# A change to a kernel

A Trainium2 kernel in raw Bass. Each change is traced through the code before it is run; then its result is given, and at the end why.

## The inputs

From the reference program:

~~~python
D_MODEL = 1024
BATCH = 1
SEQ = 512
DEPTH = 1
MEM_LEN = 256
MLA_HEADS = 8
QK_NOPE = 64
QK_ROPE = 32
V_HEAD = 64
Q_LORA = 256
KV_LORA = 256
ROPE_THETA = 10000.0
Q_BLOCK = 128
S5_GROUP_CH = 16
S5_WIDTH = 512
S5_GROUPS = S5_WIDTH // S5_GROUP_CH
S5_STATE = 64
DT_MIN = 1e-3
DT_MAX = 1e-1
XATTN_HEADS = 4
XATTN_HEAD_DIM = 128
N_EXPERTS = 64
TOP_K = 8
N_EXPERT_GROUPS = 8
TOPK_GROUPS = 4
EXPERT_FF = 256
SHARED_FF = 256
ROUTED_SCALE = 2.5
MOE_BLOCK = 128
LN_EPS = 1e-5
RMS_EPS = 1e-6
DEEPNORM_ALPHA = (2.0 * DEPTH) ** 0.25
DEEPNORM_BETA = (8.0 * DEPTH) ** -0.25
IN_SIZES = (Q_LORA, KV_LORA, QK_ROPE, S5_WIDTH, D_MODEL, D_MODEL)
IN_WIDTH = sum(IN_SIZES)
IN_OFFSETS = tuple(int(v) for v in np.cumsum(IN_SIZES)[:-1])
_first_inputs = first_inputs
_narrow_inputs = first_inputs
D_MIX = D_MODEL
D_A = D_MIX // 2
D_B = D_MIX - D_A
HEAD_DIM = 64
H_A = D_A // HEAD_DIM
H_B = D_B // HEAD_DIM
N_KV = 2
GQA = H_B // N_KV
D_KV = N_KV * HEAD_DIM
CHUNK = 128
N_GATES = 3
def setup_inputs(seed=0):
    out = dict(first_inputs(seed))
    for name, value in second_inputs(seed + 1).items():
        if name != "x":
            out[name + "_2"] = value
    return out
def setup_inputs(seed=0):
    import zlib
    import numpy as np
    out = dict(_drawn_inputs(seed))
    spreads = {}
    factors = {}
    for name, (base, spread) in spreads.items():
        noise = np.random.default_rng([zlib.crc32(name.encode()), seed]).standard_normal(out[name].shape)
        drawn = base * np.exp(spread * noise) if base else spread * noise
        out[name] = __import__('jax').numpy.asarray(drawn.astype(out[name].dtype))
    for name, factor in factors.items():
        out[name] = (out[name] * factor).astype(out[name].dtype)
    return out
~~~

## The kernel

This version passes the check below. Parts that the changes do not touch are left out, as marked.

~~~python
from contextlib import ExitStack
import numpy as np
import concourse.bass as bass
from concourse import mybir
F32 = mybir.dt.float32
I32 = mybir.dt.int32
U32 = mybir.dt.uint32
ALU = mybir.AluOpType
ACT = mybir.ActivationFunctionType
AX = mybir.AxisListType.X
P = 128
T = 512
NT = T // P
D = 1024
KD = D // P
NMEM = 256
H1, NOPE, ROPE = 8, 64, 32
# ... lines 18 to 72 left out
class Plan:
    def __init__(self, order, banks):
        self.n, self.read, self.by, self.where, self.before = {}, {}, {}, {}, {}
# ... lines 76 to 78 left out
        turn = {}
        last_s5 = max(k for k, tile in enumerate(order) if tile[0] == "s5y")
        for k, (name, i, by) in enumerate(order):
            key = (name, i)
            assert key not in self.n, key
            self.n[key] = k + 1
            count[by] += 1
            self.read[key] = count[by]
            self.by[key] = by
            if name in OWN_BANKS:
                pool = OWN_BANKS[name]
                bank = pool[turn.get(name, 0) % len(pool)]
                turn[name] = turn.get(name, 0) + 1
            else:
                bank = at % (banks if k > last_s5 else banks - 1)
                at += 1
            self.where[key] = bank
            self.before[key] = last.get(bank)
            last[bank] = key
        self.total = len(order)
        self.order = order
    def last_before(self, name, bank):
        n = self.n[name, 0]
        return [(w, i) for w, i, _ in self.order[:n - 1] if self.where[w, i] == bank][-1]
    def full(self, name, i):
# ... lines 104 to 111 stand in the diff
    def s5_in(i):
        add("s5r", i, "dve")
        add("s5i", i, "dve")
    def s5_out(i):
        if i % 4 == 3:
            add("s5y", i // 4, "dve")
    for i in range(4):
        add("u", i, "act")
    for t in range(NT):
        add("hqkv", t, "act")
        s5_in(t)
    s5_out(0)
    add("krope", 0, "dve")
    s5_out(1)
    add("gm", GM_FIRST, "act")
    for c in range(4):
        add("hT", c, "act")
    for h in range(H1):
        add("q", h, "dve")
        if h % 3 == 0:
            s5_in(4 + h // 3)
        if h % 3 == 1:
# ... lines 134 to 141 stand in the diff
        if h < H1:
            for qt in range(NT):
# ... lines 144 to 168 stand in the diff
        add("mix", i, "dve")
    for h in range(XH):
        add("kx", h, "act")
    for t in range(2):
        add("vx", t, "act")
    for c in range(KD):
        add("x1T", c, "act" if c % 2 else "dve")
    for h in range(XH):
        add("xq", h, "act")
    for h in range(XH + 2):
        if h < XH:
            for qt in range(NT):
                add("xs", 4 * h + qt, "act")
        if h >= 2:
            add("xo", h - 2, "act")
        if 1 <= h <= XH:
            for qt in range(NT):
                add("xpt", 4 * (h - 1) + qt, "act" if qt % 2 else "dve")
    for i in range(8):
        add("xa", i, "dve")
    for c in range(KD):
        add("x2T", c, "act" if c % 2 else "dve")
    add("lgT", 0, "act")
    add("lg", 0, "act")
    for c in range(2):
# ... lines 194 to 220 left out
    for qt in range(NT):
# ... lines 222 to 224 left out
    for qt in range(NT):
# ... lines 226 to 240 left out
        if 1 <= w <= NW:
            add("pt2", 5 * (w - 1) + 3, "act")
        if w + 1 < NW:
            for m in range(2):
                add("s2", 8 * (w + 1) + m, "dve")
        if w >= 2 and w % 2 == 1:
            add("o2", (w - 3) // 2, "act")
        if 1 <= w <= NW:
            add("pt2", 5 * (w - 1) + 4, "act")
        if w + 1 < NW:
            for m in range(2, 4):
                add("s2", 8 * (w + 1) + m, "dve")
    add("sb", 0, "dve")
    for i in range(6):
        add("wob", i, "dve")
    for i in range(4):
        add("h4T", i, "act")
    for i in range(6, 8):
        add("wob", i, "dve")
    for i in range(4, 8):
        add("h4T", i, "act" if i % 2 else "dve")
    for p in DOWN_PARTS:
        for t in range(2):
            add("fd", 2 * DOWN_PARTS.index(p) + t, "act" if p == "p1" else "dve")
    return o
# ... lines 266 to 281 stand in the diff
    p += [("mix", k, ("mix", 7)) for k in range(8)]
    p += [("kx", h, ("kx", h)) for h in range(4)]
    p += [("vx", k, ("vx", 1)) for k in range(4)]
    p += [("xq", h, ("xq", h)) for h in range(4)]
    p += [("xa", k, ("xa", 7)) for k in range(4)]
    for c in range(2):
        p += [("sg", c, ("sg", c)), ("su", c, ("su", c))]
    n1 = len(p)
    p += [("uv", k, ("uv", 7)) for k in range(8)]
    for what, c0, z in (("zq", 0, 0), ("kc", 0, None), ("zq", 2, 1), ("ksw", 0, 2), ("kc", 1, None)):
        p += [(what, c0, (what, c0))] if z is None else [(what, c0 + j, ("unit", G_UNITS + z)) for j in range(2)]
    p += [("vs", k, ("vs", 3)) for k in range(4)]
    p += [("w1k", k, ("ck", 1)) for k in range(4)]
    p += [("w1v", k, ("ck", 3)) for k in range(4)]
    p += [("woa", k, ("woa", 7)) for k in range(4)]
    p += [("wob", k, ("wob", 7)) for k in range(4)]
    for j in range(FT // 2):
        for n, name in ((2 * j, "fg"), (2 * j + 1, "fu")):
            p += [(name, 2 * j, ("unit", F0 + n)), (name, 2 * j + 1, ("unit", F0 + n))]
    p += [("fd", i, ("ffn", i // 2)) for i in range(FT)]
    p += [("fb", i, ("fd", 2 * DOWN_PARTS.index("p3") + 1)) for i in range(FT // 4 + 1)]
    return p, n1
PANELS, N1 = panel_plan()
def host_stream(w):
    f = np.float32
# ... lines 307 to 330 left out
    for h in range(H1):
# ... lines 332 to 334 left out
    ukv = w_ukv.reshape(256, H1, 128)
# ... lines 336 to 349 left out
    make = {
        "u": lambda i: a_panel(w_in, 544 + i * P), "hqkv": lambda i: two(w_in, i, 0),
        "krope": lambda i: a_panel(krope, 0), "q": lambda i: pair(qh, i, 4), "kn": lambda i: pair(kn, i, 4),
        "v": lambda i: two(vv, 0, 0), "gm": lambda i: a_panel(w_in, gmla0 + i * P),
        "ym": lambda i: pair(w["w_mla_o"][0], i, 2), "gs": lambda i: a_panel(w_in, gs50 + i * P),
# ... lines 355 to 449 left out
def build(nc, a, out, scratch):
    plan = Plan(psum_order(), 8)
    with ExitStack() as ctx:
# ... lines 453 to 457 left out
        def tile(name, i):
            return bank[plan.where[name, i]]
        slab1, slab2, slab3, slab4 = [sb(f"slab{i}", 4096) for i in range(1, 5)]
        slab6, slab7, slab8, slab9 = [sb(f"slab{i}", 2048) for i in range(6, 10)]
# ... lines 462 to 479 left out
        def fm(slab, k, at=0):
            return slab[:, at + k * T:at + (k + 1) * T]
# ... lines 482 to 512 left out
        def probs(v, qt, w=None):
            w = (qt + 1) * P if w is None else w
            at = (v % 2) * 1280 + pofs[qt]
            return work[:, at:at + w]
# ... lines 517 to 519 left out
        merged = slab2
        gm_home = {m: fm(slab9, 3) if m == GM_FIRST else fm(merged, m) for m in range(KD)}
# ... lines 522 to 628 left out
        READ = {p: i for i, p in enumerate(("p2", "p6", "p5 first", "p7", "p5", "p3", "p4"))}
# ... lines 630 to 692 left out
        nmax, rsum, rinv, fac = sm(4), sm(4), sm(4), sm(4)
# ... lines 694 to 702 left out
        psum_full = sem("psum_full")
        act_evac = sem("act_evac")
        dve_evac = sem("dve_evac")
# ... lines 706 to 715 left out
        max_ready, probs_ready = sem("max_ready"), sem("probs_ready")
# ... lines 717 to 744 left out
        sums_ready, t_ready, gate_ready, actf_ready = sem("sums_ready"), sem("t_ready"), sem("gate_ready"), sem("actf_ready")
# ... lines 746 to 873 left out
        def _(pe):
            closed = [0]
            def free(name, i):
                key = plan.before[name, i]
                if key:
                    pe.wait_ge(act_evac if plan.by[key] == "act" else dve_evac, plan.done(*key))
# ... lines 880 to 883 left out
            def evac(name, i):
                pe.wait_ge(act_evac if plan.by[name, i] == "act" else dve_evac, plan.done(name, i))
# ... lines 886 to 905 left out
            def s5_in(i):
                r = slice(32 * (i % 4), 32 * (i % 4) + 32)
                for name, m in (("s5r", b_re), ("s5i", b_im)):
                    product(name, i, [m[r, i // 4, :]], [fm(uT, i // 4)[r, :]])
            def s5_out(i):
                if i % 4 == 0:
                    free("s5y", i // 4)
                pe.wait_ge(s5_x, i + 1)
                r = slice(32 * (i % 4), 32 * (i % 4) + 32)
                dst = tile("s5y", i // 4)[r, :]
                nc.tensor.matmul(dst, c_re[:, i, :], s5xr[i % 2], start=True, stop=False)
                mm = nc.tensor.matmul(dst, c_im[:, i, :], s5xi[i % 2], start=False, stop=True)
                if i % 4 == 3:
                    close(mm, "s5y", i // 4)
                else:
                    mm.then_inc(s5_used, 1)
# ... lines 922 to 962 left out
            for t in range(NT):
# ... lines 964 to 970 left out
                    pe.wait_ge(in_const, 16)
                    evac("u", 3)
                s5_in(t)
            s5_out(0)
            need("krope", 0)
            product("krope", 0, mcols("krope", 0, KD), [fm(xT, k) for k in range(KD)])
            s5_out(1)
            def gm(m):
                need("gm", m)
                product("gm", m, mcols("gm", m, KD), [fm(xT, k) for k in range(KD)])
            gm(GM_FIRST)
            for c in range(4):
                pe.wait_ge(norm_ready, NORM["hq"] + 4)
                turn("hT", c, [hq[:, t, c * P:(c + 1) * P] for t in range(NT)])
            for h in range(H1):
                if h == 0:
                    evac("hT", 1)
                if h % 4 == 0:
                    need("q", h // 4)
                product("q", h, mcols("q", h // 4, 2, 2 * (h % 4)), [fm(hT, k) for k in range(2)])
                if h % 3 == 0:
                    s5_in(4 + h // 3)
                if h % 3 == 1:
                    s5_out(2 + h // 3)
            need("kn", 0)
# ... lines 996 to 1003 stand in the diff
                        [panel("v", 0)[:, k * 512:(k + 1) * 512] for k in range(2)])
            for h in range(H1 + 2):
                if h < H1:
                    evac("q", h)
                    evac("kn", h // 2)
                    pe.wait_ge(khat_ready, h // 4 + 1)
                    for qt in range(NT):
                        free("s", 4 * h + qt)
                        dst = tile("s", 4 * h + qt)
                        nc.tensor.matmul(dst[:, 0:(qt + 1) * P], fm(qhat, h)[:, qt * P:(qt + 1) * P],
                                         fm(khat, h)[:, 0:(qt + 1) * P], start=True, stop=False)
                        mm = nc.tensor.matmul(dst[:, qt * P:(qt + 1) * P], ident, cst("causal"), start=False, stop=True)
                        close(mm, "s", 4 * h + qt)
                if h >= 2:
                    g = h - 2
                    evac("pt", 4 * g + 2)
                    evac("pt", 4 * g + 3)
                    evac("v", 3)
                    free("o", g)
                    r = slice(64 * (g % 2), 64 * (g % 2) + 64)
                    for k in range(NT):
# ... lines 1025 to 1055 stand in the diff
                    key = plan.last_before("memT" if n == 0 else "kc", i)
                    pe.wait_ge(act_evac if plan.by[key] == "act" else dve_evac, plan.done(*key))
                elif p == "p1":
                    pe.wait_ge(unit_kept, n)
                else:
                    pe.wait_ge(unit_read, 7 * (n - 1) + READ[p] + 1)
                for k in range(kn):
                    mm = nc.tensor.matmul(bank[i][:, 0:256], w[:, k * P:(k + 1) * P], x[:, k, :], start=(k == 0), stop=(k == kn - 1))
                mm.then_inc(unit_part, 1)
            def g_unit(n, kn, weights, at, blocks_, tb, t0):
                a11, a12, a21, a22 = weights
                h11, h12, h21, h22 = blocks_
                g_product(n, "p1", a11, h11, kn)
                g_product(n, "p2", a12, h21, kn)
                pe.wait_ge(sums_ready, 4 * n + 1)
                pe.wait_ge(t_ready, t0 + 1)
                g_product(n, "p5", at(1), tb[0], kn)
                pe.wait_ge(sums_ready, 4 * n + 2)
                pe.wait_ge(t_ready, t0 + 2)
                g_product(n, "p6", at(2), tb[1], kn)
                pe.wait_ge(sums_ready, 4 * n + 3)
                pe.wait_ge(t_ready, t0 + 3)
                g_product(n, "p7", at(3), tb[2], kn)
                pe.wait_ge(sums_ready, 4 * n + 4)
                g_product(n, "p3", at(4), h22, kn)
# ... lines 1081 to 1098 left out
            for i in range(8):
# ... lines 1100 to 1103 left out
                product("mix", i, [fm(merged, k)[:, t * P:(t + 1) * P] for k in range(KD)],
# ... lines 1105 to 1126 left out
            for h in range(XH + 2):
# ... lines 1128 to 1140 left out
                if 1 <= h <= XH:
                    g = h - 1
                    for qt in range(NT):
                        pe.wait_ge(probs_ready, 32 + 4 * g + qt + 1)
# ... lines 1145 to 1409 left out
            pe.wait_ge(gate_ready, SIGS + KD + 2)
# ... lines 1411 to 1573 left out
            assert closed[0] == plan.total
        @block.scalar
        def _(act):
            def full(name, i):
                act.wait_ge(psum_full, plan.full(name, i))
            def copy(name, i, dst, src, scale=1.0):
                full(name, i)
                nc.scalar.activation(dst, src, ACT.Copy, scale=scale).then_inc(act_evac, 1)
            def s5_rounds(i):
                k = s5k[i % 2]
                nc.scalar.activation(k, iota_t[:, :], ACT.Identity, scale=phi[:, i:i + 1], bias=magic).then_inc(act_step, 1)
                astep[0] += 1
                act.wait_ge(act_step, astep[0])
                nc.scalar.activation(k, k, ACT.Identity, bias=minus_magic).then_inc(s5_tab, 1)
            def s5_tables(i):
                act.wait_ge(s5_frac, i + 1)
                if i >= 2:
                    act.wait_ge(s5_x, i - 1)
                c, s = s5cos[i % 2], s5sin[i % 2]
                nc.scalar.activation(c, s5f, ACT.Abs).then_inc(act_step, 1)
                astep[0] += 1
                nc.scalar.activation(s, s5f, ACT.Sin, scale=SIN_SCALE)
                act.wait_ge(act_step, astep[0])
                nc.scalar.activation(c, c, ACT.Sin, scale=-SIN_SCALE, bias=half_pi).then_inc(s5_tab, 1)
                if i + 1 < NST:
# ... lines 1599 to 1605 stand in the diff
                                     accum_out=rsum[:, m % 4:m % 4 + 1]).then_inc(act_evac, 1)
            def sum_squares(src, dst, junk):
                nc.scalar.activation(junk, src, ACT.Square, accum_out=dst)
            act.dma_start(cols[:, :], a["cols"]).then_inc(in_cols, 16)
            act.dma_start(rope_k.bitcast(I32), a["positions"].broadcast_to([P, T])).then_inc(in_cols, 16)
            act.dma_start(const[:, :], a["const"]).then_inc(in_const, 16)
            act.wait_ge(in_cols, 32)
            act.wait_ge(pool_init, 1)
            dt, ardt, cth, sth, absf = s5tmp[:, 0:16], s5tmp[:, 16:32], s5tmp[:, 64:80], s5tmp[:, 80:96], s5tmp[:, 208:224]
            nc.scalar.activation(dt, colr("log_dt"), ACT.Exp).then_inc(s5_c, 1)
            act.wait_ge(s5_phi, 1)
            nc.scalar.activation(mag, ardt, ACT.Exp).then_inc(s5_c, 1)
            nc.scalar.activation(sth, phi, ACT.Sin, scale=SIN_SCALE).then_inc(s5_c, 1)
            nc.scalar.activation(absf, phi, ACT.Abs).then_inc(act_step, 1)
            act.wait_ge(act_step, 1)
            nc.scalar.activation(cth, absf, ACT.Sin, scale=-SIN_SCALE, bias=half_pi).then_inc(s5_c, 1)
            astep[0] = 1
            s5_rounds(0)
            act.wait_ge(rope_arg, 2)
            nc.scalar.activation(rope_q[:, :], rope_q[:, :], ACT.Sin, scale=col("sign", 0)).then_inc(rope_tab, 1)
            nc.scalar.activation(rope_k, rope_k, ACT.Sin, scale=col("sign", 1)).then_inc(rope_tab, 1)
            s5_tables(0)
            for i in range(4):
                copy("u", i, fm(uT, i), tile("u", i)[:, :])
            for t in range(NT):
                copy("hqkv", t, hq[:, t, :], tile("hqkv", t)[:, :])
                act.wait_ge(act_evac, plan.done("hqkv", t))
                for b in range(2):
                    nc.scalar.activation(fm(hT, 2 * (t % 2) + b)[:, 0:256], hq[:, t, 256 * b:256 * b + 256], ACT.Square,
                                         accum_out=sumsq[:, 2 * t + b:2 * t + b + 1]).then_inc(sumsq_ready, 1)
                    act.wait_ge(sumsq_ready, 2 * t + b + 1)
                if t < 3:
                    s5_tables(t + 1)
            copy("gm", GM_FIRST, gm_home[GM_FIRST], tile("gm", GM_FIRST)[:, :])
            for c in range(4):
                g = col("q_norm_g", c) if c < 2 else col("kv_norm_g", c - 2)
                copy("hT", c, fm(hT, c), tile("hT", c)[:, :], g)
            for i in range(4, 7):
                s5_tables(i)
            act.wait_ge(krope_ready, 1)
            for i in range(2):
                dst = khat[64:128, 4 * i * T:4 * (i + 1) * T].rearrange("p (h n) -> p h n", h=4)
                nc.scalar.activation(dst, krope[64:128, :].unsqueeze(1).broadcast_to([64, 4, T]), ACT.Copy).then_inc(khat_ready, 1)
            for c in range(4):
# ... lines 1650 to 1662 stand in the diff
                            ("pt", 4 * (h - 2) + qt) if h >= 2 else None)
                if h >= 2:
# ... lines 1665 to 1674 stand in the diff
                        full("pt", 4 * g + qt)
                        if g >= 2:
                            full("o", g - 2)
# ... lines 1678 to 1692 stand in the diff
            act.dma_start(gb[:, D:2 * D], a["rows"][1:2, :].broadcast_to([P, D])).then_inc(in_ln, 16)
            act.dma_start(xtok[:, :], a["x_tm"]).then_inc(in_xtok, 16)
            for t in range(2):
                act.dma_start(memtok[t], a["mem"][t * P:(t + 1) * P, :]).then_inc(in_mem, 16)
            act.dma_start(s5x[:, 0:512], a["w_router"]).then_inc(in_misc, 16)
            act.dma_start(s5x[:, 512:768], a["cmp_w2"]).then_inc(in_misc, 16)
            act.dma_start(gate_b, a["rows"][8:9, 0:24].broadcast_to([P, 24])).then_inc(in_misc, 16)
            act.dma_start(rt_bias, a["rows"][9:10, 0:64].broadcast_to([P, 64])).then_inc(in_misc, 16)
            for n in range(G_UNITS):
                act.wait_ge(unit_part, 7 * n + 1)
                if n >= 2:
                    act.wait_ge(unit_read, 7 * n - 7)
                nc.scalar.activation(g_kept(n, 0), bank[PART["p1"]][:, 0:256], ACT.Copy).then_inc(unit_kept, 1)
                if n % 3 < 2:
                    act.wait_ge(unit_read, 7 * n + 7)
                    x = g_out(n)
                    nc.scalar.activation(x, x, ACT.Sigmoid).then_inc(gate_ready, 1)
                if n >= G_UNITS - 4:
                    c = n - (G_UNITS - 4)
                    full("memT", c)
                    for j in range(2):
                        k = 2 * c + j
                        i = nc.scalar.activation(memT[:, k * 256:(k + 1) * 256], tile("memT", c)[:, 256 * j:256 * j + 256],
                                                 ACT.Identity, scale=col("mem_g", k), bias=col("mem_b", k))
                    i.then_inc(act_evac, 1)
            for h in range(XH):
                copy("kx", h, kxT[:, h, :], tile("kx", h)[:, 0:256])
            for t in range(2):
                copy("vx", t, vx[:, t, :], tile("vx", t)[:, :])
            for c in range(1, KD, 2):
                copy("x1T", c, fm(x1T, c), tile("x1T", c)[:, :])
# ... lines 1724 to 1726 left out
            for h in range(XH):
                copy("xq", h, fm(xqT, h), tile("xq", h)[:, :], XD ** -0.5)
            for h in range(XH + 2):
# ... lines 1730 to 1733 left out
                if h >= 2:
                    copy("xo", h - 2, fm(oxT, h - 2), tile("xo", h - 2)[:, :])
                if 1 <= h <= XH:
                    g = h - 1
                    for qt in (1, 3):
# ... lines 1739 to 1741 left out
                        nc.scalar.activation(probsT(g)[:, 0:2, qt * P:(qt + 1) * P],
                                             tile("xpt", 4 * g + qt)[:, 0:256].rearrange("p (k n) -> p k n", n=P),
                                             ACT.Copy).then_inc(act_evac, 1)
            for c in range(1, KD, 2):
                full("x2T", c)
                nc.scalar.activation(fm(x2T, c), tile("x2T", c)[:, :], ACT.Identity, scale=col("ln2_g", c),
                                     bias=col("ln2_b", c)).then_inc(act_evac, 1)
            act.wait_ge(lg_parts, 1)
            copy("lgT", 0, lgT, tile("lgT", 0)[:, :])
            full("lg", 0)
            nc.scalar.activation(score, tile("lg", 0)[:, 0:256], ACT.Sigmoid).then_inc(act_evac, 1)
# ... lines 1753 to 1755 left out
            for c in range(2):
                full("sg", c)
                nc.scalar.activation(shsig[c], tile("sg", c)[:, :], ACT.Silu).then_inc(act_evac, 1)
                if c == 0:
                    index_column(0)
            def x_copy(b, s_full, n_full, s_ready):
                act.wait_ge(s_full, n_full)
                for j in range(2):
                    i = nc.scalar.activation(xe[b][:, 4 * j:4 * j + 4, :],
                                             bank[j][:, 0:4 * CAP].rearrange("p (k n) -> p k n", n=CAP), ACT.Copy)
# ... lines 1766 to 1769 left out
            def y_full(b, at, s_full, n_full, s_ready):
                act.wait_ge(s_full, n_full)
                nc.scalar.activation(ye[b][0:CAP, 0:512], bank[at][0:CAP, :], ACT.Copy).then_inc(s_ready, 1)
            def y_rest(e, b):
                act.wait_ge(dn2_full, 4 * e + 4)
                for g in range(2):
                    i = nc.scalar.activation(ye[b][64:96, 256 * g:256 * g + 256], bank[4][32 * g:32 * g + 32, 0:256], ACT.Copy)
# ... lines 1777 to 1782 left out
            def e_block(u, b, first=0, last=NE):
# ... lines 1784 to 1794 left out
                if b >= 2 or steady:
# ... lines 1796 to 1798 left out
                    for half in range(2):
                        i = nc.scalar.activation(ye[b % 2][0:32, 512 * half:512 * half + 512], bank[2 + half][96:128, :], ACT.Copy)
# ... lines 1801 to 1825 left out
            for k in (4, 5, 7):
                for t in range(NT):
                    nc.scalar.activation(diag[k][t], ident, ACT.Copy, scale=w_main[:, 4 * k + t:4 * k + t + 1]).then_inc(diag_ready, 1)
# ... lines 1829 to 1843 left out
            def scaled(t):
                act.wait_ge(rstd_ready, H2_ROOT[t])
                at = REQUESTS[H2_ROOT[t] - 1][0]
                nc.scalar.activation(tm(hid2, t), tm(x3, t), ACT.Copy, scale=rstd[:, at:at + 1]).then_inc(norm_ready, 1)
            def tile_turned(t):
                for h in range(2):
                    full("hT2", 2 * t + h)
                    for j in range(4):
                        c = 4 * h + j
                        i = nc.scalar.activation(fm(h2T, c)[:, t * P:(t + 1) * P], tile("hT2", 2 * t + h)[:, j * P:(j + 1) * P],
                                                 ACT.Copy, scale=col("norm_mix", c))
                    i.then_inc(act_evac, 1)
            def uv_out(i):
                full("uv", i)
                nc.scalar.activation((ug, vg)[i % 2][:, i // 2, :], tile("uv", i)[:, :], ACT.Gelu_apprx_tanh).then_inc(act_evac, 1)
# ... lines 1859 to 1876 left out
            act.wait_ge(act_evac, plan.done("uv", 7))
# ... lines 1878 to 1880 left out
            for z in range(Z_UNITS):
# ... lines 1882 to 1885 left out
                nc.scalar.activation(z_kept(z, 0), bank[PART["p1"]][:, 0:256], ACT.Copy).then_inc(unit_kept, 1)
                if z < 2:
                    act.wait_ge(unit_read, 7 * n + 7)
                    nc.scalar.activation(z_out[z], z_out[z], ACT.Copy, scale=64 ** -0.5).then_inc(gate_ready, 1)
            for t in range(NT):
                full("vs", t)
                nc.scalar.activation(vsw[:, t, :], tile("vs", t)[:, 0:256], ACT.Copy)
                nc.scalar.activation(gates[:, t, :], tile("vs", t)[:, 256:280], ACT.Copy).then_inc(act_evac, 1)
            act.wait_ge(cmp_ready, 1)
            nc.scalar.activation(gates, gates, ACT.Sigmoid).then_inc(act_ready, 1)
            for c in range(4):
                full("ck", c)
                dst = (h1k, h1v)[c // 2][:, c % 2, :].rearrange("p (j n) -> p j n", j=2)[:, :, 0:NC_]
                nc.scalar.activation(dst, tile("ck", c)[:, 0:62].rearrange("p (j n) -> p j n", j=2),
                                     ACT.Gelu_apprx_tanh).then_inc(act_evac, 1)
            act.wait_ge(dve_evac, plan.done("sv", 7))
            for c in range(4):
                copy("aT", c, fm(aT, c), tile("aT", c)[:, :], col("out_a", c))
            full("kcc", 0)
            for j in range(2):
                r = slice(64 * j, 64 * j + 64)
                i = nc.scalar.activation(kcT[r, j, 0:NC_], tile("kcc", 0)[r, 0:NC_], ACT.Copy)
            i.then_inc(act_evac, 1)
            copy("vcc", 0, vcR, tile("vcc", 0)[:, 0:128].rearrange("p (j n) -> p j n", j=2))
# ... lines 1910 to 1915 left out
            def nsa_exp(w, m):
# ... lines 1917 to 1920 left out
                nc.scalar.activation(x, x, ACT.Exp, scale=-1.0, bias=nsa_min[:, at:at + 1],
                                     accum_out=nsa_sum[:, at:at + 1]).then_inc(exp_ready, 1)
            def nsa_turned(w, m):
# ... lines 1924 to 1929 left out
                nc.scalar.activation(nsa_pT(w, 512 * m, 512 * m + 512), tile("pt2", 5 * w + m)[:, :], ACT.Copy).then_inc(act_evac, 1)
            for w in range(NW + 2):
# ... lines 1932 to 1944 left out
                if w >= 2 and w % 2 == 1:
# ... lines 1946 to 1948 left out
                    nc.scalar.activation(fm(bT, i), tile("o2", i)[:, :], ACT.Copy, scale=col("out_b", i)).then_inc(act_evac, 1)
                if 1 <= w <= NW:
                    nsa_turned(w - 1, 4)
            def half_turned(i):
                full("h4T", i)
                for j in range(2):
                    c = 2 * (i % 4) + j
                    ins = nc.scalar.activation(fm(h4T, c)[:, 256 * (i // 4):256 * (i // 4) + 256], tile("h4T", i)[:, 256 * j:256 * j + 256],
                                               ACT.Copy, scale=col("norm_ffn", c))
                ins.then_inc(act_evac, 1)
            for i in range(4):
                half_turned(i)
            for n in range(2):
                act.wait_ge(unit_part, 7 * F0 + unit_at(n, "p1") + 1)
                nc.scalar.activation(kept(n, 0), unit_bank(n, "p1"), ACT.Copy).then_inc(unit_kept, 1)
            for i in (5, 7):
                half_turned(i)
            for n in range(1, UNITS):
                if n >= 2:
                    act.wait_ge(unit_part, 7 * (F0 + n) + 1)
                    act.wait_ge(unit_read, max(7 * (F0 + n) - 7, 7 * F0 + 14))
                    nc.scalar.activation(kept(n, 0), unit_bank(n, "p1"), ACT.Copy).then_inc(unit_kept, 1)
                if n % 2 == 1:
                    act.wait_ge(unit_read, 7 * (F0 + n) if n > 1 else 7 * F0 + 13)
                    x = unit_out(n - 1)
                    nc.scalar.activation(x, x, ACT.Silu).then_inc(gate_ready, 1)
            for t in range(2):
                copy("fd", t, p1_kept[t], tile("fd", t)[:, :])
        @block.vector
        def _(dve):
# ... lines 1979 to 1986 left out
            def full(name, i):
                dve.wait_ge(psum_full, plan.full(name, i))
            def ts(out_, in_, s1, s2, op0, op1=ALU.bypass):
                return nc.vector.tensor_scalar(out_, in_, s1, s2, op0, op1)
            def tt(out_, x, y, op):
                return nc.vector.tensor_tensor(out_, x, y, op)
            def stt(out_, x, s, y, op0, op1):
                return nc.vector.scalar_tensor_tensor(out_, x, s, y, op0, op1)
            def copy(name, i, dst, src):
                full(name, i)
                nc.vector.tensor_copy(dst, src).then_inc(dve_evac, 1)
# ... lines 1998 to 2032 left out
            def s5_core(i):
                dve.wait_ge(s5_tab, 2 * i + 2)
                c, s = s5cos[i % 2], s5sin[i % 2]
                zr, zi = s5zr[i % 2], s5zi[i % 2]
                if i >= 1:
                    dve.wait_ge(s5_z, i)
                if i >= 2:
                    dve.wait_ge(s5_x, i - 1)
                full("s5r", i)
                tt(s5wr, tile("s5r", i)[:, :], c, ALU.mult)
                tt(zr, tile("s5r", i)[:, :], s, ALU.mult).then_inc(dve_evac, 1)
                full("s5i", i)
                tt(s5wi, tile("s5i", i)[:, :], c, ALU.mult)
                tt(zi, tile("s5i", i)[:, :], s, ALU.mult).then_inc(dve_evac, 1)
                if i + 1 < NST:
                    s5_turns(i + 1)
                dve.wait_ge(dve_evac, plan.done("s5i", i))
                tt(s5wr, s5wr, zi, ALU.add)
                link(tt(s5wi, s5wi, zr, ALU.subtract))
                m = mag[:, i:i + 1].broadcast_to([P, T])
                nc.vector.tensor_tensor_scan(zr, m, s5wr, 0.0, ALU.mult, ALU.add)
                nc.vector.tensor_tensor_scan(zi, m, s5wi, 0.0, ALU.mult, ALU.add).then_inc(s5_z, 1)
# ... lines 2055 to 2059 left out
            def root(src, scale, eps):
                at, w = REQUESTS[asked[0]]
                asked[0] += 1
                ts(var[:, at:at + w], src, scale, eps, ALU.mult, ALU.add).then_inc(var_ready, 1)
# ... lines 2064 to 2100 left out
            link(nc.vector.reciprocal(den, den))
# ... lines 2102 to 2114 left out
            link(tt(p2, c_im, crb, ALU.mult))
            link(tt(c_re, c_re, crb, ALU.mult))
            link(tt(c_re, c_re, p1, ALU.subtract))
            link(tt(p0, p0, p2, ALU.add))
            link(ts(c_im, p0, -1.0, None, ALU.mult))
            for i in range(3):
                s5_core(i)
            dve.wait_ge(sumsq_ready, 8)
            dve.wait_ge(act_evac, plan.done("hqkv", 3))
            r8, n = root(sumsq, 1.0 / 256, 1e-6)
            dve.wait_ge(rstd_ready, n)
            for t in range(NT):
                ts(hq[:, t, 0:256], hq[:, t, 0:256], r8[:, 2 * t:2 * t + 1], None, ALU.mult)
                ts(hq[:, t, 256:512], hq[:, t, 256:512], r8[:, 2 * t + 1:2 * t + 2], None, ALU.mult).then_inc(norm_ready, 1)
            s5_core(3)
            dve.wait_ge(rope_tab, 2)
            full("krope", 0)
            tt(krope[64:128, :], tile("krope", 0)[0:64, :], rope_k[0:64, :], ALU.mult)
            tt(krope_t[64:128, :], tile("krope", 0)[64:128, :], rope_k[64:128, :], ALU.mult).then_inc(dve_evac, 1)
            dve.wait_ge(dve_evac, plan.done("krope", 0))
            tt(krope[64:128, :], krope[64:128, :], krope_t[64:128, :], ALU.add).then_inc(krope_ready, 1)
            for h in range(H1):
                full("q", h)
                tt(fm(qhat, h), tile("q", h)[:, :], rope_q[:, :], ALU.mult).then_inc(dve_evac, 1)
                if h % 3 == 0:
# ... lines 2140 to 2146 stand in the diff
                                        negate=True).then_inc(max_ready, 1)
            def softmax_scale(name, i, p, gates_=None):
                dve.wait_ge(act_evac, plan.done(name, i + 3))
                link(nc.vector.reciprocal(rinv, rsum))
                f = rinv
                if gates_ is not None:
                    link(tt(fac, rinv, gates_, ALU.mult))
                    f = fac
                for qt in range(NT):
                    ts(p(qt), p(qt), f[:, qt:qt + 1], None, ALU.mult).then_inc(probs_ready, 1)
            def turned(name, i, g, qt, width, out_name, out_i):
                full(name, i)
                if out_name:
                    full(out_name, out_i)
                k = width // P
                nc.vector.tensor_copy(probsT(g)[:, 0:k, qt * P:(qt + 1) * P],
                                      tile(name, i)[:, 0:width].rearrange("p (k n) -> p k n", n=P)).then_inc(dve_evac, 1)
            for h in range(H1 + 2):
# ... lines 2165 to 2191 stand in the diff
                def add(dst, p, y, part=None):
                    dve.wait_ge(unit_part, 7 * n + PART[p] + 1)
                    if part:
                        dve.wait_ge(unit_read, 7 * n + part)
                    tt(dst, bank_of(p), y, ALU.add).then_inc(unit_read, 1)
                dve.wait_ge(unit_kept, n + 1)
                add(x[:, 0:256], "p2", p1)
                add(u2, "p6", p1)
                add(u4, "p5", u2, part=2)
                add(u3, "p7", u2)
                add(x[:, 768:1024], "p5", u3, part=4)
                add(x[:, 256:512], "p3", u4)
                add(x[:, 512:768], "p4", u3)
            def token_block(i, out_, x, y):
                if i > 0:
                    dve.wait_ge(t_ready, i)
                tt(out_, x, y, ALU.subtract).then_inc(t_ready, 1)
            def four_sums(n, at, a11, a12, a21, a22, between=()):
                for s_, (i, x, y, op) in enumerate(((1, a21, a22, ALU.add), (2, at(1), a11, ALU.subtract),
                                                    (3, a11, a21, ALU.subtract), (4, a12, at(2), ALU.subtract))):
                    if between:
                        token_block(*between[s_])
                    if i in (2, 4):
                        dve.wait_ge(sums_ready, 4 * n + i // 2)
                    tt(at(i), x, y, op).then_inc(sums_ready, 1)
# ... lines 2217 to 2228 left out
            full("ym", KD - 1)
# ... lines 2230 to 2232 left out
            for n in range(G_UNITS):
                q, kind = n // 3, n % 3
                if kind == 0:
                    dve.wait_ge(act_evac, plan.done("gm", KD - 1))
# ... lines 2237 to 2241 left out
                if kind == 2:
                    a, b, v = g_out(n - 2), g_out(n - 1), g_out(n)
                    dve.wait_ge(gate_ready, SIGS + 2 * q + 2)
# ... lines 2245 to 2247 left out
                    x = merged[:, 1024 * q:1024 * q + 1024]
# ... lines 2249 to 2271 left out
            for c in range(0, KD, 2):
                copy("x1T", c, fm(x1T, c), tile("x1T", c)[:, :])
            for h in range(XH + 1):
# ... lines 2275 to 2281 left out
                if h < XH:
                    softmax_scale("xs", 4 * h, lambda qt: xprobs(h, qt))
# ... lines 2284 to 2310 left out
            dve.wait_ge(act_evac, plan.done("lg", 0))
# ... lines 2312 to 2359 left out
            def shared_hidden(c):
                full("su", c)
                dve.wait_ge(act_evac, plan.done("sg", c))
# ... lines 2363 to 2376 left out
            link(nc.vector.reciprocal(wsum, wsum))
# ... lines 2378 to 2539 left out
            dve.wait_ge(act_evac, plan.done("hT2", 7))
# ... lines 2541 to 2557 left out
            dve.wait_ge(act_evac, plan.done("vs", 3))
# ... lines 2559 to 2575 left out
            for qt in range(NT):
# ... lines 2577 to 2580 left out
                link(nc.vector.reciprocal(m, m))
# ... lines 2582 to 2605 left out
            def nsa_factor(w, half):
# ... lines 2607 to 2609 left out
                link(nc.vector.reciprocal(nsa_inv[:, at:at + 4], nsa_sum[:, at:at + 4]))
# ... lines 2611 to 2684 left out
            dve.wait_ge(act_evac, plan.done("h4T", 7))
# ... lines 2686 to 2689 left out
                def add(n, dst, p, y, part=None):
                    dve.wait_ge(unit_part, 7 * F0 + unit_at(n, p) + 1)
                    if part:
                        dve.wait_ge(unit_read, 7 * F0 + read_at(n, part) + 1)
                    tt(dst, unit_bank(n, p), y, ALU.add).then_inc(unit_read, 1)
# ... lines 2695 to 2709 left out
            for n in range(UNITS):
# ... lines 2711 to 2716 left out
                if n % 2 == 1:
                    dve.wait_ge(unit_read, 7 * (F0 + n) + 7)
                    dve.wait_ge(gate_ready, SIGS + KD + 2 + j + 1)
# ... lines 2720 to 2757 left out
            for t in range(2):
# ... lines 2759 to 2761 left out
                dve.wait_ge(act_evac, plan.done("fd", t))
# ... lines 2763 to 2999 left out
~~~

## The check

Each version is built for the chip and then run in the instruction-level simulator with its race detector on. The run must end, and the outputs must be finite and agree with the reference within bounds. A version can fail by a data race, a semaphore race, a deadlock, NaN or inf, wrong values, a read of memory that it has not written, or a refusal by the build. The simulator fills memory that was never written with NaN and refuses most reads of bytes that still belong to an earlier tile.

## Change 1, to the kernel above

~~~diff
--- before.py
+++ after.py
@@ -104,8 +104,8 @@
         return self.n[name, i]
     def done(self, name, i):
         return self.read[name, i]
-GM_FIRST, GM_LAST = 6, 7
-S5_AT = {**{h: 8 + h for h in range(6)}, 8: 14}
+GM_FIRST = 6
+GM_AT = {**{h: h for h in range(GM_FIRST)}, 8: 7}
 def psum_order():
     o = []
     add = lambda name, i, by: o.append((name, i, by))
@@ -134,8 +134,6 @@
             s5_out(2 + h // 3)
     for c in range(4):
         add("kn", c, "act")
-    s5_in(7)
-    s5_out(5)
     for t in range(NT):
         add("v", t, "act")
     for h in range(H1 + 2):
@@ -144,25 +142,21 @@
                 add("s", 4 * h + qt, "act")
         if h >= 2:
             add("o", h - 2, "act")
-        if h < GM_FIRST:
-            add("gm", h, "act")
-        if h in S5_AT:
-            s5_in(S5_AT[h])
+        if h < H1:
+            s5_in(7 + h)
+        if h in GM_AT:
+            add("gm", GM_AT[h], "act")
         if 1 <= h <= H1:
             for qt in range(NT):
                 add("pt", 4 * (h - 1) + qt, "act" if qt % 2 else "dve")
-        if h < H1:
-            s5_out(6 + h)
+        if h == H1:
+            s5_in(15)
+        if h <= H1:
+            s5_out(5 + h)
     for m in range(KD):
-        if m == 6:
-            add("gm", GM_LAST, "act")
-        if m == 7:
-            s5_out(15)
         add("ym", m, "dve")
-        if m == 0:
-            s5_in(15)
-        if m == 4:
-            s5_out(14)
+        if m in (1, 4):
+            s5_out(14 + m // 4)
     for c in range(4):
         add("memT", c, "act")
     for i in range(8):
@@ -266,16 +260,15 @@
 G_UNITS = 3 * KD // 2
 Z_UNITS = 3
 F0 = G_UNITS + Z_UNITS
-SIGS = GM_FIRST + 1
+SIGS = KD
 def panel_plan():
     p = [("u", i, ("u", i)) for i in range(4)]
     p += [("hqkv", i, ("hqkv", 3)) for i in range(4)]
     p += [("krope", 0, ("krope", 0)), ("gm", GM_FIRST, ("gm", GM_FIRST))]
     p += [("q", i, ("q", 4 * i + 3)) for i in range(2)]
     p += [("kn", 0, ("kn", 3)), ("v", 0, ("v", 3))]
-    p += [("gm", m, ("gm", m)) for m in range(GM_FIRST)]
-    p += [("ym", i, ("ym", 2 * i + 1)) for i in range(3)]
-    p += [("gm", GM_LAST, ("gm", GM_LAST)), ("ym", 3, ("ym", 7))]
+    p += [("gm", m, ("gm", m)) for m in GM_AT.values()]
+    p += [("ym", i, ("ym", 2 * i + 1)) for i in range(4)]
     for q in range(KD // 2):
         p += [("gs", m, ("unit", 3 * q)) for m in (2 * q, 2 * q + 1)]
         p += [("glu", m, ("unit", 3 * q + 2)) for m in (2 * q, 2 * q + 1)]
@@ -996,8 +989,6 @@
             evac("hT", 3)
             for c in range(4):
                 product("kn", c, mcols("kn", 0, 2, 2 * c), [fm(hT, 2 + k) for k in range(2)])
-            s5_in(7)
-            s5_out(5)
             need("v", 0)
             for t in range(NT):
                 product("v", t, [fm(hT, 2 + k)[:, t * P:(t + 1) * P] for k in range(2)],
@@ -1025,31 +1016,27 @@
                         mm = nc.tensor.matmul(tile("o", g)[r, k * P:T], v_tok[:, k, 64 * g:64 * g + 64],
                                               probsT(g)[:, k, k * P:T], start=(k == 0), stop=(k == NT - 1))
                     close(mm, "o", g)
-                if h < GM_FIRST:
-                    gm(h)
-                if h in S5_AT:
-                    s5_in(S5_AT[h])
+                if h < H1:
+                    s5_in(7 + h)
+                if h in GM_AT:
+                    gm(GM_AT[h])
                 if 1 <= h <= H1:
                     g = h - 1
                     for qt in range(NT):
                         pe.wait_ge(probs_ready, 4 * g + qt + 1)
                         turn("pt", 4 * g + qt, [probs(g, qt)[:, k * P:(k + 1) * P] for k in range(qt + 1)])
-                if h < H1:
-                    s5_out(6 + h)
+                if h == H1:
+                    s5_in(15)
+                if h <= H1:
+                    s5_out(5 + h)
             for m in range(KD):
-                if m == 6:
-                    gm(GM_LAST)
-                if m == 7:
-                    s5_out(15)
                 if m % 2 == 0:
                     need("ym", m // 2)
                 if m == 0:
                     evac("o", 7)
                 product("ym", m, mcols("ym", m // 2, 4, 4 * (m % 2)), [fm(oT, k) for k in range(4)])
-                if m == 0:
-                    s5_in(15)
-                if m == 4:
-                    s5_out(14)
+                if m in (1, 4):
+                    s5_out(14 + m // 4)
             def g_product(n, p, w, x, kn):
                 i = PART[p]
                 if n in (0, G_UNITS):
@@ -1599,7 +1586,7 @@
                     s5_rounds(i + 1)
             astep = [0]
             def exp(name, n, m, dst, width, freed):
-                act.wait_ge(max_ready, m + 1)
+                act.wait_ge(max_ready, m + 1 + min(m // 4, H1))
                 if freed:
                     full(*freed)
                 nc.scalar.activation(dst, tile(name, n)[:, 0:width], ACT.Exp, bias=nmax[:, m % 4:m % 4 + 1],
@@ -1650,13 +1637,12 @@
                 full("kn", c)
                 nc.scalar.activation(fm(khat, 2 * c)[0:64, :], tile("kn", c)[0:64, :], ACT.Copy)
                 nc.scalar.activation(fm(khat, 2 * c + 1)[0:64, :], tile("kn", c)[64:128, :], ACT.Copy).then_inc(act_evac, 1)
-            s5_tables(7)
             for t in range(NT):
                 copy("v", t, v_tok[:, t, :], tile("v", t)[:, :])
             act.dma_start(scratch["y"][0:CAP * PITCH, :], a["zeros"].broadcast_to([CAP * PITCH, D])).then_inc(y_pad, 16)
             for h in range(H1 + 2):
-                if h in S5_AT and h < H1:
-                    s5_tables(S5_AT[h])
+                if h <= H1:
+                    s5_tables(7 + h)
                 if h < H1:
                     for qt in range(NT):
                         exp("s", 4 * h + qt, 4 * h + qt, probs(h, qt), (qt + 1) * P,
@@ -1665,10 +1651,8 @@
                     g = h - 2
                     r = slice(64 * (g % 2), 64 * (g % 2) + 64)
                     copy("o", g, fm(oT, g // 2)[r, :], tile("o", g)[r, :])
-                if h < GM_FIRST:
-                    copy("gm", h, gm_home[h], tile("gm", h)[:, :])
-                if h == H1:
-                    s5_tables(S5_AT[h])
+                if h in GM_AT:
+                    copy("gm", GM_AT[h], gm_home[GM_AT[h]], tile("gm", GM_AT[h])[:, :])
                 if 1 <= h <= H1:
                     g = h - 1
                     for qt in (1, 3):
@@ -1678,15 +1662,16 @@
                         nc.scalar.activation(probsT(g)[:, 0:qt + 1, qt * P:(qt + 1) * P],
                                              tile("pt", 4 * g + qt)[:, 0:(qt + 1) * P].rearrange("p (k n) -> p k n", n=P),
                                              ACT.Copy).then_inc(act_evac, 1)
+                if h < H1:
+                    act.wait_ge(max_ready, 5 * h + 5)
+                    for qt in range(NT):
+                        nc.scalar.activation(probs(h, qt), probs(h, qt), ACT.Copy, scale=rinv[:, qt:qt + 1]).then_inc(probs_ready, 1)
             def gelu(j):
                 act.wait_ge(y_ready, j + 1)
                 nc.scalar.activation(fm(yT, j), fm(yT, j), ACT.Gelu_apprx_tanh).then_inc(gelu_ready, 1)
-            act.wait_ge(act_evac, plan.done("gm", GM_FIRST - 1))
-            for m in range(GM_FIRST + 1):
+            act.wait_ge(act_evac, plan.done("gm", KD - 1))
+            for m in range(KD):
                 nc.scalar.activation(fm(merged, m), gm_home[m], ACT.Sigmoid).then_inc(gate_ready, 1)
-            s5_tables(15)
-            full("gm", GM_LAST)
-            nc.scalar.activation(gm_home[GM_LAST], tile("gm", GM_LAST)[:, :], ACT.Sigmoid).then_inc(act_evac, 1)
             for j in range(NT):
                 gelu(j)
             act.dma_start(gb[:, 0:D], a["rows"][0:1, :].broadcast_to([P, D])).then_inc(in_ln, 16)
@@ -2140,7 +2125,6 @@
                     s5_core(4 + h // 3)
                 if h == 4:
                     s5_y(0)
-            s5_core(7)
             def softmax_max(name, i, m, width):
                 full(name, i)
                 nc.vector.tensor_reduce(nmax[:, m % 4:m % 4 + 1], tile(name, i)[:, 0:width], AX, ALU.max,
@@ -2165,27 +2149,27 @@
                 if h < H1:
                     for qt in range(NT):
                         softmax_max("s", 4 * h + qt, 4 * h + qt, (qt + 1) * P)
-                if h in S5_AT and h < H1:
-                    s5_core(S5_AT[h])
+                if h < H1:
+                    s5_core(7 + h)
+                    dve.wait_ge(act_evac, plan.done("s", 4 * h + 3))
+                    if h >= 1:
+                        dve.wait_ge(probs_ready, 4 * h)
+                    nc.vector.reciprocal(rinv, rsum).then_inc(max_ready, 1)
                 if 1 <= h <= H1:
                     g = h - 1
                     for qt in (0, 2):
                         turned("pt", 4 * g + qt, g, qt, (qt + 1) * P, "o" if g >= 2 else None, g - 2)
-                if h in (1, 5):
+                if h == H1:
+                    s5_core(15)
+                if h in (2, 6):
                     s5_y(1 + h // 4)
-                if h < H1:
-                    softmax_scale("s", 4 * h, lambda qt: probs(h, qt))
             for m in range(KD):
-                if m < 2:
-                    s5_core(14 + m)
-                if m == 7:
+                full("ym", m)
+                dve.wait_ge(gate_ready, m + 1)
+                tt(fm(merged, m), tile("ym", m)[:, :], fm(merged, m), ALU.mult).then_inc(dve_evac, 1)
+                if m == 4:
+                    dve.wait_ge(gate_ready, GM_FIRST + 1)
                     s5_y(3)
-                full("ym", m)
-                if m == GM_LAST:
-                    dve.wait_ge(act_evac, plan.done("gm", m))
-                else:
-                    dve.wait_ge(gate_ready, m + 1)
-                tt(fm(merged, m), tile("ym", m)[:, :], fm(merged, m), ALU.mult).then_inc(dve_evac, 1)
             dve.wait_ge(dve_evac, plan.done("ym", KD - 1))
             def add_parts(n, x, kept_at, bank_of):
                 p1, u2, u3, u4 = [kept_at(i) for i in range(4)]
~~~

### Trace

1. Hunks in order.
- `GM_AT` is {0:0,…,5:5, 8:7}. It replaces `GM_LAST` and `S5_AT`.
- `psum_order`: `s5_in(7+h)` runs for h<8 and `s5_in(15)` at h=8. `s5_out(5+h)` runs for h≤8, with outputs 14 and 15 after ym 1 and 4. gm 7 moves to h=8.
- `SIGS` goes from 7 to 8. The panel list moves gm 7 before the ym panels.
- The PE loops mirror the plan.
- `exp` waits on `max_ready` with an added `min(m//4, H1)`.
- ACT: s5 tables move, gm 7 is copied at h=8, a scaling of `probs` by `rinv` is added, and there are eight sigmoids.
- DVE: one s5 core per head, a bare reciprocal incrementing `max_ready`, and s5_y moved to h=2, h=6 and m=4.

2. Do the `max_ready` counts agree? DVE now adds four maxima and one reciprocal per head. For m=4h+qt the wait is 5h+qt+1.
- Head 0: exps wait 1..4, scaling waits 5.
- Head 1: exps wait 6..9, scaling waits 10.
- Head 7: exps wait 36..39, scaling waits 40.
- Cross-attention with m=32 waits 41, the first count after 40.

All printed increments come from DVE. Other uses of `max_ready`, if any, are in omitted lines. The printed sequence is consistent.

3. Are `rsum`, `rinv` and `nmax` protected?
- The reciprocal follows `dve.wait_ge(act_evac, plan.done("s", 4 * h + 3))`, so all four accumulated sums have landed.
- Exp of head h+1 waits for at least 5h+6, which is beyond the reciprocal's 5h+5, so `rsum` is not overwritten early.
- The next `nmax` writes come after the same act_evac wait.
- Before `rinv` is rewritten, `dve.wait_ge(probs_ready, 4 * h)` requires the previous scalings. That is 4 at h=1 and 28 at h=7.
- At h=0 no earlier scaling exists.

4. ACT rewrites `probs` in place after its own exp. Is program order the only protection? No. The exp increments act_evac, DVE waits for it, and ACT waits `max_ready` 5h+5. The chain covers completion of the exps as well as the reciprocal.
- PE's `pe.wait_ge(probs_ready, 4 * g + qt + 1)` reads only scaled columns.
- Exp of head h+2 reuses the half only after the matching pt is full.
- The scale is a [128,1] SBUF slice on a Copy, a form the Trainium skill's "ScalarE: Activation LUTs" allows: scale may be a per-partition pointer.

5. Does `probs_ready`, now incremented by ACT and later by DVE, admit a mixed wait? ACT supplies 1..32. DVE's first cross-attention increment is 33. DVE has by then waited for the sigmoids' `gate_ready`, which ACT issues after the last scaling. PE also waited for 32. The two groups are separated.

6. Does the PSUM plan match each engine?
- PE closes s, o, s5r/s5i, gm, pt, then s5y when present, in plan order.
- ACT reads s, o, gm, pt1, pt3. DVE reads s5r/s5i, pt0, pt2, then s5y.
- At h=0 there is s5 7 and output 5. At h=2 there is s5 9 and output 7, closing s5y 1; DVE calls `s5_y(1)` after the pt copies.
- At h=6 output 11 closes s5y 2, and `1 + h // 4` is 2.
- At h=8 the order is o 6, gm 7, pt of head 7, s5 15, output 13. ACT and DVE agree.
- h=9 has o 7 only.
- ym 0, ym 1, output 14, ym 2..4, output 15, s5y 3, ym 5 matches DVE's `if m == 4`.

The done counts therefore follow real order.

7. Can the new order block? With the rotating seven banks (whether o rotates is in omitted `OWN_BANKS`), take a middle head, h=4.
- s5r and s5i of 11 replace pt tiles of head 2, read at h=3.
- gm 4 and pt need the exps of head 4 and o 2, which ACT does before its pt reads.
- The next head's s tiles need core 11, gm 4 and pt0. None needs head-5 scores.

The scaling at h=4 waits DVE's reciprocal, behind core 11. That core needs `s5_in(11)`, issued before PE waits for head-3 pt. Head-3 pt needs scaling from ACT's previous trip. No cycle closes.

8. Are the s5 recurrences satisfiable?
- `s5_tables(7+h)` needs `s5_frac` 8+h, made by the preceding core, and `s5_x` 6+h, for core 5+h.
- At h=0 that is core 6's turns and x 5. At h=8 it is core 14's turns and x 13.
- Core i waits `s5_tab` 2i+2 from tables issued before the exps on ACT.
- PE output 8 at h=3 waits the s5y 1 reader, done by DVE at h=2. Output 12 at h=7 waits s5y 2, read at h=6.

The Pool body is omitted. PE still supplies outputs in ascending order.

9. After s5y 3, the rotation widens to eight banks starting at ym 5. Could ym 5 land on the s5y bank while it is unread? `plan.before` records the occupant and `free` waits for its reader. DVE executes `s5_y(3)` before ym 5, and PE has closed output 15 before ym 5. This neither overlaps nor deadlocks.

10. Does y 3 overwrite the saved gm 6 in slab9 too soon? DVE executes `dve.wait_ge(gate_ready, GM_FIRST + 1)`, which is 7. Sigmoid 6 is the seventh increment, so its source has been read. DVE's merged product at m waits m+1, including 8 for m=7. ACT first waits for gm 7's evacuation, which covers every gm copy. The old special act_evac branch is gone, and `SIGS=KD` moves the later thresholds by the one added increment.

11. Panel order after v is gm 0..5, 7, ym 0..3. PE asks in that order, and the release keys ym 1,3,5,7 exist. The total is unchanged. gm 7 now writes merged block 7 at h=8. Former aliases of slab2 block 7 stand in omitted lines, so that earlier write cannot be fully closed.

12. Nothing printed gives a fault. The riskiest new access is ACT's in-place scaling through shared `rinv`. It is closed by `act.wait_ge(max_ready, 5 * h + 5)` in one direction and `dve.wait_ge(probs_ready, 4 * h)` in the other. Residual doubt is the omitted slab2 aliases and Pool waits. The forecast is that the version should pass.

Verdict before the run: it passes the check (chance of passing: 83 in 100).

### Result

The version passed the check. It also gave the right result on a Trainium2 chip.

## Why change 1 passed

A near version failed with a data race:

~~~text
RaceCondition: Single-core race (core 0)
WRITE(slab9) without proper synchronization with prior op READ(slab9) which is Activation instruction #228, but this WRITE is only synchronized with Activation instructions through #226.
Prior Instruction I-6120 : ACT Activation out=[dt.float32@slab2_set+3072:[[4096, 128], [1, 512]]] in=[dt.float32@slab9_set+1536:[[2048, 128], [1, 512]], 0, 1, 0] func=ActivationFunctionType.Sigmoid  update:S[gate_ready]++1
[cut]
~~~

From that version to this one:

~~~diff
--- before.py
+++ after.py
@@ -2169,4 +2169,5 @@
                 tt(fm(merged, m), tile("ym", m)[:, :], fm(merged, m), ALU.mult).then_inc(dve_evac, 1)
                 if m == 4:
+                    dve.wait_ge(gate_ready, GM_FIRST + 1)
                     s5_y(3)
             dve.wait_ge(dve_evac, plan.done("ym", KD - 1))
~~~

The easiest place to break is `s5_y(3)`, moved from before `ym` 7 to just after `ym` 4. `gm_home` keeps gate `GM_FIRST`, number 6, in `fm(slab9, 3)`, and ACT reads it in its seventh sigmoid. At m=4, DVE has only waited for `gate_ready` 5, which covers sigmoids 0 to 4.

The line `dve.wait_ge(gate_ready, GM_FIRST + 1)` raises that to 7 before `s5_y(3)` writes. The body of `s5_y` is left out, but the near version's message supplies the pair. The read is the sigmoid with output `slab2_set+3072`, block 6, and input `slab9_set+1536`, block 3. It is instruction #228, while the write was ordered only through #226. The distance of two instructions fits sigmoid 4 against sigmoid 6. The only differing line is this wait.

In the earlier passing kernel, `s5_y(3)` ran at m=7, after the m=6 trip had waited for `gate_ready` 7, so the order came from the loop itself. The deciding rule comes from the code and the message: a write by another engine must be synchronized with the last read of those bytes, here by waiting for the seventh sigmoid's `gate_ready` increment. The new scaling by `rinv` is ordered both ways by `max_ready` 5h+5 and `probs_ready` 4h.

The trace in hindsight. The forecast was right. Step 10 decided it: it named the saved gate 6 in slab9, the wait for 7 and the seventh sigmoid. Step 12 ranked the in-place scaling as riskiest, though the near version shows that the slab9 write is the one that fails when its wait is missing. Steps 7 and 8 rested on the left-out `OWN_BANKS`, step 8 also on the left-out Pool body, and step 11 on left-out uses of slab2. The result settles those doubts for this version: neither a hang nor a race on slab2 block 7 appeared in the simulator, and the chip gave the right result.

To carry over. When a write into a reused slab moves earlier in a loop whose trips each wait for one more increment, recount which increment covers the last reader of those bytes at the new place. If the loop's own wait is lower, look for an explicit wait on that reader.
